# A change to a kernel

A Trainium2 kernel in raw Bass. Each change is traced through the code before it is run; then its result is given, and at the end why.

## The inputs

From the reference program:

~~~python
D_MODEL = 1024
BATCH = 1
SEQ = 512
DEPTH = 1
HEAD_DIM = 64
NSA_HEADS = 8
NSA_KV_HEADS = 2
NSA_GROUP = NSA_HEADS // NSA_KV_HEADS
CMP_BLOCK = 32
CMP_STRIDE = 16
CMP_HIDDEN = 256
SLC_BLOCK = 64
N_SELECT = 16
WINDOW = 512
NSA_Q_BLOCK = 64
N_BRANCH = 3
CONV_CHANNELS = 256
CONV_WIDTH = 31
GLA_HEADS = 4
GLA_KEY_DIM = 128
GLA_VALUE_DIM = 256
GLA_GATE_RANK = 16
GLA_TAU = 16.0
GLA_CHUNK = 64
REL_BUCKETS = 32
REL_MAX_DIST = 128
D_FF = -(-8 * D_MODEL // (3 * 256)) * 256
PLE_DIM = 256
EPS = 1e-6
NEG = -1e30
BIG = 1e30
D_MIX = NSA_HEADS * HEAD_DIM + CONV_CHANNELS + GLA_VALUE_DIM
IN_SPLITS = (
    NSA_HEADS * HEAD_DIM,
    NSA_KV_HEADS * HEAD_DIM, NSA_KV_HEADS * HEAD_DIM,
    NSA_KV_HEADS * HEAD_DIM, NSA_KV_HEADS * HEAD_DIM,
    NSA_KV_HEADS * HEAD_DIM, NSA_KV_HEADS * HEAD_DIM,
    NSA_HEADS * N_BRANCH,
    2 * CONV_CHANNELS,
    GLA_KEY_DIM, GLA_KEY_DIM, GLA_VALUE_DIM,
    GLA_GATE_RANK,
    GLA_VALUE_DIM,
)
D_IN = sum(IN_SPLITS)
def setup_inputs(seed=0):
    out = dict(first_inputs(seed))
    for name, value in second_inputs(seed + 1).items():
        if name != "x":
            out[name + "_2"] = value
    return out
def setup_inputs(seed=0):
    import zlib
    import numpy as np
    out = dict(_drawn_inputs(seed))
    spreads = {}
    factors = {'cmp_pos_k': 24.436,
     'cmp_b1_k': 64.0,
     'cmp_pos_v': 3.146,
     'cmp_b1_v': 8.0,
     'conv_b': 5.1,
     'conv_ln_g': 3.04,
     'conv_ln_b': 8.0,
     'gla_b_alpha': 8.0,
     'gla_norm_g': 3.86,
     'ple_norm_g': 6.85,
     'ctx_2': 3.646,
     'c_ctx_2': 5.158,
     'norm1_g_2': 3.135,
     'norm2_g_2': 15.519,
     'decay_w2_2': 46.031,
     'iclr_a2_2': 7.875,
     'k_k_2': 200.0,
     'k_a_2': 5.39,
     'gn_g_2': 64.0,
     'gn_b_2': 200.0,
     'fourier_g_2': 40.168,
     'ffn_conv_b_2': 38.456}
    for name, (base, spread) in spreads.items():
        noise = np.random.default_rng([zlib.crc32(name.encode()), seed]).standard_normal(out[name].shape)
        drawn = base * np.exp(spread * noise) if base else spread * noise
        out[name] = jnp.asarray(drawn.astype(out[name].dtype))
    for name, factor in factors.items():
        out[name] = (out[name] * factor).astype(out[name].dtype)
    return out
~~~

## The kernel

This version passes the check below. Parts that the changes do not touch are left out, as marked.

~~~python
import math
from contextlib import ExitStack, contextmanager
import numpy as np
import concourse.bass as bass
from concourse import mybir
F32 = mybir.dt.float32
ALU = mybir.AluOpType
ACT = mybir.ActivationFunctionType
AX = mybir.AxisListType
P = 128
D = 1024
KT = D // P
S = 512
CTX = 256
T2 = CTX + S
EPS = 1e-6
NEG = -1e30
NPAIR = 4
QT = S // P
NCMP = S // 16 - 1
CONV_W = 31
FT = 2816 // P
C = 64
NCH = S // C
# ... lines 25 to 31 stand in the diff
_last, _turns = [-1] * NWIDE, [0] * NWIDE
for _n, _c in STREAM:
    UNIT0[_n] = NUNITS
    for _ in range(_c):
        _s = min(range(NWIDE if _n in WIDE else NSLOTS), key=lambda k: _last[k])
        _turns[_s] += 1
        SLOT.append(_s)
        TURN.append(_turns[_s])
        FREED.append(_last[_s] + 1)
        _last[_s] = NUNITS
        NUNITS += 1
HALF = FT // 2
CHUNKS = [(0, 4), (4, 8), (8, 11)]
ADA1 = [2 if _n < 6 else 1 for _n in range(FT)]
def pair_unit(n):
    return UNIT0["ffn1"] + 2 * n + sum(ADA1[:n + 1])
# ... lines 48 to 60 left out
class Steps:
    def __init__(self, eng, sem):
        self.eng, self.sem, self.total, self.index, self.per = eng, sem, 0, None, 0
    def did(self, ins):
        ins.then_inc(self.sem, 1)
        self.total += 1
    def wait(self, engine=None):
        value = self.total if self.index is None else self.index * self.per + self.total
        (engine or self.eng).wait_ge(self.sem, value)
    def did_but(self, n, make):
        value = self.total - n
        self.eng.wait_ge(self.sem, value if self.index is None else self.index * self.per + value)
        self.did(make())
    def link(self, ins):
        self.did(ins)
        self.wait()
    @contextmanager
    def loop(self, n, per):
        with self.eng.Fori(0, n) as i:
            start, self.index, self.per = self.total, i, per
            yield i
            assert self.total - start == per, (self.total - start, per)
        self.index, self.total = None, start + n * per
class Events:
    def __init__(self, sem, tag, orders, alone=()):
        self.sem_of, self.first, self.given = {}, {}, {}
        for engine, order in orders.items():
# ... lines 88 to 106 left out
def build(nc, A, out, upto=99, dump=None):
    with ExitStack() as ctx:
        sem_of = {}
        def sem(name):
            if name not in sem_of:
                sem_of[name] = ctx.enter_context(nc.semaphore(name))
            return sem_of[name]
        SB_COLS = 53200
        mem = ctx.enter_context(nc.sbuf_tensor("mem", [P, SB_COLS], F32))
        psum = ctx.enter_context(nc.psum_tensor("psum", [P, 8, 512], F32))
        ps = [psum[:, b, :] for b in range(8)]
# ... lines 118 to 123 left out
            def take(self, *dims):
                n = int(np.prod(dims))
                assert self.at + n <= self.end, (self.at, n, self.end)
                ap = mem[:, self.at:self.at + n]
                self.at += n
                if len(dims) == 1:
                    return ap
                names = "abcd"[:len(dims)]
                return ap.rearrange(f"p ({' '.join(names)}) -> p {' '.join(names)}",
                                    **dict(zip(names, dims)))
# ... lines 134 to 136 left out
        ring = base.take(4, 8, P)
# ... lines 138 to 142 left out
        hT = base.take(KT, T2)
        sqr = base.take(KT, S)
        mod = base.take(48, 2)
# ... lines 146 to 175 left out
        bias = Region(wn.offset, wn.offset + 8 * S).take(8, S)
# ... lines 177 to 188 left out
        low = [r_att.take(2) for _ in range(2)]
# ... lines 190 to 221 left out
        ring2 = r2.take(NWIDE - NSLOTS, 8, P)
        hX = [hT[:, 0:4, S:T2], hT[:, 4:8, S:T2], r2.take(4, CTX)]
# ... lines 224 to 233 left out
        units_done = sem("units_done")
        landed = [sem(f"landed{j}") for j in range(NWIDE)]
        stage_done = sem("stage_done")
# ... lines 237 to 240 left out
        def stage(f):
            if len(built) < upto:
                built.append(f)
                stages.append([f()])
            return f
        def joined(f):
            if len(built) < upto:
                built.append(f)
                stages[-1].append(f())
            return f
        def run(eng, key, steps):
            for n, parts in enumerate(stages):
                if n:
                    eng.wait_ge(stage_done, 4 * n)
                for part in parts:
                    if key in part:
                        part[key](eng, steps)
                eng.drain().then_inc(stage_done, 1)
        def load(eng, name, dst, src):
            eng.dma_start(dst, src).then_inc(sem("ld_" + CHAINS.get(name, (name,))[0]), 16)
            loaded[name] = True
        def arrived(eng, *names):
            for name in names:
# ... lines 264 to 270 stand in the diff
            for j in range(count):
                unit_landed(pe, u0 + j)
                use(held(u0 + j), j).then_inc(units_done, 1)
        def product(pe, w, rhs, dst, ready=None):
            for k in range(8):
                if ready:
                    ready(pe, k)
                last = pe.matmul(dst, w[:, k, :], rhs(k), start=(k == 0), stop=(k == 7))
            return last
        def linear_pe(pe, u0, count, rhs, bank_free, banks=4, ready=None):
            def use(w, j):
                pe.wait_ge(bank_free, j + 1)
                return product(pe, w, rhs, ps[j % banks], ready)
            per_unit(pe, u0, count, use)
        norms, residuals = [0, 0, None, 0], [0]
        norm_sems = [sem("norm_" + x) for x in ("squared", "added", "summed", "rooted", "scaled", "shifted")]
        def norm(src, dst, g, n=S, shift=None, source=None, pooled=True, before_sum=None, after_sum=None,
                 rows=None, late_rows=None, columns=None, folded=False, order=range(KT)):
            squared, added, summed, rooted, scaled, shifted = norm_sems
# ... lines 290 to 293 left out
            sums = norms[3] = norms[3] + pooled
            def act(eng, steps):
                if r:
                    eng.wait_ge(summed, r)
                else:
                    eng.wait_ge(sem("eps_set"), 1)
                for k in order:
                    if source:
                        source(eng, k)
                    if folded:
                        eng.activation(dst(k), src(k), ACT.Copy, scale=g(k)).then_inc(scaled, 1)
                    eng.activation(sqr[:, k, 0:n], src(k), ACT.Square).then_inc(squared, 1)
                if rows:
                    rows(eng)
                eng.wait_ge(summed, r + 1)
                steps.link(eng.activation(rstd2[:, 0:n], ps[7][:, 0:n], ACT.Ln, scale=1.0 / D, bias=eps))
                eng.activation(rstd[:, 0:n], rstd2[:, 0:n], ACT.Exp, scale=-0.5).then_inc(rooted, 1)
                if late_rows:
                    late_rows(eng)
                if shift is not None:
                    for k in range(KT):
                        eng.wait_ge(scaled, KT * r + k + 1)
                        eng.activation(dst(k), dst(k), ACT.Identity, bias=shift(k)).then_inc(shifted, 1)
            def pool(eng, steps):
# ... lines 318 to 320 left out
                eng.sem_inc(added, 1)
# ... lines 322 to 347 left out
        def normed(order=range(KT)):
            s, n = norms[2]
            def ready(eng, k):
                eng.wait_ge(s, n + order.index(k) + 1)
# ... lines 352 to 390 left out
        def norm1():
            squared, added_, summed, rooted, scaled, shifted = norm_sems
# ... lines 393 to 415 left out
            def sums(eng):
# ... lines 417 to 435 left out
        def front():
            free, swap, blocked, cleared = sem("in1_free"), sem("cmp_swap"), sem("cmp_blocked"), sem("cmp_cleared")
            u0 = UNIT0["in1"]
            ready = normed()
            slot_of = {name: k for k, name in enumerate(SLOTS)}
            def bank(name):
# ... lines 442 to 630 left out
                load(eng, "bias", bias, bias_tiles.rearrange("h p t -> p h t"))
# ... lines 632 to 670 left out
            def dve(eng, steps):
# ... lines 672 to 694 left out
                    eng.tensor_tensor(gl_k, gl_t[2], zT[:, ZGK, :], ALU.mult).then_inc(fr.of("laid"), 1)
# ... lines 696 to 701 left out
                def taps():
                    for m in range(2):
                        eng.memset(cvh[:, m, 0:CONV_W - 1], 0.0)
                        taken(eng, f"ca{m}")
                        steps.did(eng.tensor_tensor(cvh[:, m, CONV_W - 1:CONV_W - 1 + S], zT[:, ZCU + m, :], cvt[:, m, :],
                                                    ALU.mult))
                    steps.wait()
                    for k in range(CONV_W):
                        for m in range(2):
                            w = col("conv_w", 2 * k + m)
                            if k == 0:
                                steps.did(eng.tensor_scalar(cva[:, m, :], cvh[:, m, 0:S], w, col("conv_b", m), ALU.mult, ALU.add))
                                continue
                            tap = lambda: eng.scalar_tensor_tensor(cva[:, m, :], cvh[:, m, k:k + S], w, cva[:, m, :],
                                                                   ALU.mult, ALU.add)
                            if k < CONV_W - 1:
                                steps.did_but(1, tap)
                            else:
                                if m == 0:
                                    steps.wait()
                                tap().then_inc(fr.of("convolved"), 1)
                def states():
# ... lines 724 to 731 left out
                    for n in range(1, NCH - 1):
                        ins = eng.scalar_tensor_tensor(gl_st[:, n + 1, :], gl_st[:, n, :], gl_dn[:, n:n + 1], gl_st[:, n + 1, :],
# ... lines 734 to 945 left out
                def keep(u):
                    n = P if order[u][1] is None else nkeys(u)
                    eng.wait_ge(turned, u + 1)
                    for g in range(2):
                        last = eng.copy(pt[u % 2][g][:, 0:n], ps[4 + g][:, 0:n])
                    last.then_inc(kept, 1)
# ... lines 952 to 1006 left out
        def ada_columns(eng, steps, turn, lo, hi, banks, gained):
            eng.wait_ge(turned_, turn)
            for n, at in enumerate(range(lo, hi, 16)):
                to = min(at + 16, hi)
# ... lines 1011 to 1019 left out
        def residual(tag, rhs, ktiles=8, gate=None, ready=None, primed=False, before=None, after=None):
            free = sem("residual_free")
            u0, per, r = UNIT0[tag], -(-ktiles // 8), 12 * residuals[0]
# ... lines 1023 to 1035 left out
            def dve(eng, steps):
# ... lines 1037 to 1040 left out
                for m in range(8):
                    eng.wait_ge(units_done, u0 + 4 * (per - 1) + m % 4 + 1 + 4 * per * (m // 4))
                    x = xT[:, m, :]
                    if gate is None:
                        ins = eng.tensor_tensor(x, x, ps[m % 4], ALU.add)
                    else:
                        ins = eng.scalar_tensor_tensor(x, ps[m % 4], gate(m), x, ALU.mult, ALU.add)
# ... lines 1048 to 1056 left out
        PAIRED = (0, 4, 1, 5, 2, 6, 3, 7)
        folds = []
        hX_put = sem("f1_x_put")
# ... lines 1060 to 1070 left out
        def lay_weights(eng, done, base, w1, w2, to, nk):
            at = (slice(None), slice(0, nk), slice(None))
            hi = (slice(None), slice(4, 4 + nk), slice(None))
            eng.tensor_tensor(to[:, 0][at], w2[at], w2[hi], ALU.add).then_inc(done, 1)
            eng.tensor_tensor(to[:, 2][at], w1[at], w2[at], ALU.subtract).then_inc(done, 1)
            eng.wait_ge(done, base + 1)
            eng.tensor_tensor(to[:, 1][at], to[:, 0][at], w1[at], ALU.subtract).then_inc(done, 1)
        def lay_last_weights(eng, done, base, w1, to, nk):
            at = (slice(None), slice(0, nk), slice(None))
            eng.wait_ge(done, base + 3)
            eng.tensor_tensor(to[:, 3][at], w1[:, 4:4 + nk, :], to[:, 1][at], ALU.subtract).then_inc(done, 1)
# ... lines 1082 to 1089 left out
        f1_sums = sem("weights_laid")
        weights_laid = [4 * FT]
# ... lines 1092 to 1099 left out
        def out1():
            def after(eng, steps, m):
                if m == 7:
                    lay_tokens(eng, steps, 7)
                    return
                lay_tokens(eng, steps, m)
                if m == 6:
                    pair_sums(eng, 0)
                    pair_last_sum(eng, 0)
# ... lines 1109 to 1112 left out
        def norm_ffn():
            parts, sums, rooted = norm(lambda k: xT[:, k, :], lambda k: hT[:, k, 0:S], lambda k: col("ffn_g", k),
# ... lines 1115 to 1119 left out
        def ffn1():
            made, kept, taken, scaled, silued, multiplied = (sem("f1_" + x) for x in (
                "made", "kept", "taken", "scaled", "silued", "multiplied"))
            ready = normed()
            sums, rooted = folds[-1]
            out_added = added()
            def bank_y(n):
                return ps[n % 2][:, 0:CTX]
            def bank_z(n):
                return ps[2 + n % 2][:, 0:CTX]
            bank_x = ps[6][:, 0:CTX]
            order = [(kind, n) for step in range(FT + 1) for kind, n in
                     (("11", step), ("s1", step), ("s4", step - 1), ("s2", step), ("12", step)) if 0 <= n < FT]
            def after(kind, n):
                return order.index((kind, n)) + 1
            def pe(eng, steps):
                def half(dst, w, rhs, start=True, stop=True, before=None):
                    for k in range(4):
                        if before:
                            before(k)
                        last = eng.matmul(dst, w[:, k, :], rhs(k), start=start and k == 0, stop=stop and k == 3,
                                          skip_group_check=True)
                    return last
# ... lines 1143 to 1148 left out
                def p12(n):
                    if n:
                        eng.wait_ge(taken, 4 * (n - 1) + 1)
                    half(bank_x, held(pair_unit(n))[:, 4:8], lambda k: hT[:, 4 + k, 0:CTX],
                         before=lambda k: ready(eng, 4 + k)).then_inc(made, 1)
# ... lines 1154 to 1159 left out
                def s1(n):
# ... lines 1161 to 1163 left out
                    half(bank_z(n), wsum[:, n % 2, 0], lambda k: hX[0][:, k, :], stop=False,
                         before=lambda k: eng.wait_ge(hX_put, k + 1)).then_inc(made, 1)
                def s2(n):
                    eng.wait_ge(f1_sums, 4 * n + 3)
                    eng.wait_ge(kept, 3 * n + 1)
                    half(bank_y(n), wsum[:, n % 2, 1], lambda k: hX[1][:, k, :], start=False, stop=False,
                         before=lambda k: eng.wait_ge(hX_put, 4 + 3 * k + 1)).then_inc(made, 1)
                def s3(n):
                    eng.wait_ge(f1_sums, 4 * n + 4)
                    eng.wait_ge(kept, 3 * n + 2)
                    half(bank_y(n), wsum[:, n % 2, 2], lambda k: hT[:, k, CTX:S], start=False, stop=False,
                         before=lambda k: eng.wait_ge(hX_put, 4 + 3 * k + 2)).then_inc(units_done, 1)
                def s4(n):
# ... lines 1177 to 1198 left out
            def act(eng, steps):
                load(eng, "pT", pT, A["pT"])
                rows = 0
                for n in range(FT):
# ... lines 1203 to 1222 left out
                    eng.copy(tail, bank_y(n)).then_inc(kept, 1)
# ... lines 1224 to 1230 left out
            def dve(eng, steps):
                def place(n, side):
                    return upT[:, side, :] if n % 2 else actT[:, n // 2 + HALF * side, :]
                def scale(t, r, n, count):
                    eng.wait_ge(taken, count)
                    eng.tensor_tensor(t, t, r, ALU.mult).then_inc(scaled, 1)
                for n in range(FT + 1):
                    m = n - 1
                    if n:
                        eng.wait_ge(kept, 3 * m + 3)
                        eng.wait_ge(made, after("s1", m))
                        eng.tensor_tensor(place(m, 1)[:, CTX:S], bank_z(m), tail, ALU.add).then_inc(taken, 1)
                        eng.wait_ge(units_done, pair_unit(m) + 2)
                        if m == 0:
                            rooted(eng)
                        eng.tensor_tensor(place(m, 1)[:, 0:CTX], bank_y(m), rstd[:, 0:CTX], ALU.mult).then_inc(taken, 1)
# ... lines 1247 to 1249 left out
                        eng.wait_ge(made, after("s4", m))
                        eng.tensor_tensor(place(m, 0)[:, CTX:S], bank_z(m), mid, ALU.add).then_inc(taken, 1)
                        scale(place(m, 0), rstd, m, 4 * m + 4)
                    if n + 1 < FT:
                        pair_sums(eng, n + 1)
                        pair_last_sum(eng, n + 1)
                    if n and m % 2:
                        q = m // 2
                        eng.wait_ge(taken, 4 * m + 3)
                        for side in (1, 0):
                            eng.wait_ge(silued, 2 * q + 2 - side)
                            eng.wait_ge(scaled, 2 * m + 2 - side)
                            g = actT[:, q + HALF * side, :]
                            eng.tensor_tensor(g, g, upT[:, side, :], ALU.mult).then_inc(multiplied, 1)
                    if n == 7:
                        ctx_root(eng, steps)
                    if n < FT:
                        eng.wait_ge(made, after("12", n))
                        eng.wait_ge(kept, 3 * n + 1)
                        eng.tensor_tensor(place(n, 0)[:, 0:CTX], bank_x, head, ALU.add).then_inc(taken, 1)
            def pool(eng, steps):
                for q in range(HALF):
# ... lines 1272 to 1278 stand in the diff
            pairs_done[0] += 4
            u0 = UNIT0[tag]
            p1, u2, u3 = work
            a, b, c, d = (ps[k] for k in banks)
            lo, hi = slice(0, CTX), slice(CTX, S)
            def unit(j):
                return u0 + per * j + per - 2
            def pe(eng, steps):
                for j in range(12):
                    m, (k0, k1) = j // 3, CHUNKS[j % 3]
                    u, to = unit(j), sums[:, j % 2]
                    first, last_ = j % 3 == 0, j % 3 == 2
                    def part(dst, w, rhs, opens, closes):
                        for k in range(k1 - k0):
                            ins = eng.matmul(dst, w[:, k, :], rhs(k0 + k), start=opens and first and k == 0,
                                             stop=closes and last_ and k == k1 - k0 - 1,
                                             skip_group_check=True)
# ... lines 1296 to 1299 left out
                    if j == 0 and before:
                        before(eng)
                    if between:
                        between(eng, j)
                    if m == 0:
                        eng.wait_ge(act_laid, laid + 4 * k1)
                    unit_landed(eng, u)
                    freed(2)
                    if first and m:
                        eng.wait_ge(kept, r + m)
                    part(a[:, lo], held(u), lambda k: low(k)[:, lo], True, False)
                    ins = part(a[:, hi], held(u)[:, 4:8], lambda k: high(k)[:, lo], False, True)
                    if last_:
                        ins.then_inc(made, 1)
                    freed(4)
                    eng.wait_ge(summed, s0 + 4 * j + 3)
                    part(b[:, lo], to[:, 1], lambda k: extras[:, 1, k, :], True, False)
                    ins = part(b[:, hi], to[:, 2], lambda k: low(k)[:, hi], False, True)
                    if last_:
                        ins.then_inc(made, 1)
                    freed(10)
                    eng.wait_ge(summed, s0 + 4 * j + 4)
                    part(c[:, lo], to[:, 0], lambda k: extras[:, 0, k, :], True, False).then_inc(units_done, 1)
                    ins = part(c[:, hi], to[:, 3], lambda k: high(k)[:, hi], False, True)
                    if last_:
                        ins.then_inc(made, 1)
                    freed(11)
                    unit_landed(eng, u + 1)
                    part(d[:, lo], held(u + 1)[:, 4:8], lambda k: extras[:, 2, k, :], True, True).then_inc(units_done, 1)
            def weights(eng, j):
                n = CHUNKS[j % 3][1] - CHUNKS[j % 3][0]
                unit_landed(eng, unit(j))
                unit_landed(eng, unit(j) + 1)
                if j >= 2:
                    eng.wait_ge(units_done, unit(j - 2) + 2)
                lay_weights(eng, summed, s0 + 4 * j, held(unit(j)), held(unit(j) + 1), sums[:, j % 2], n)
                lay_last_weights(eng, summed, s0 + 4 * j, held(unit(j)), sums[:, j % 2], n)
            def dve(eng, steps):
                def add(x, src, m):
                    if gate:
                        eng.scalar_tensor_tensor(x, src, gate(m), x, ALU.mult, ALU.add).then_inc(taken, 1)
# ... lines 1341 to 1346 stand in the diff
                    m = j // 3
                    t = 11 * (r + m)
                    x, y = xT[:, m, :], xT[:, m + 4, :]
                    eng.wait_ge(made, 3 * (r + m) + 1)
                    eng.wait_ge(kept, r + m + 1)
                    add(x[:, lo], a[:, lo], m)
                    eng.wait_ge(taken, t + 1)
                    add(x[:, lo], a[:, hi], m)
                    if j < 11:
                        weights(eng, j + 1)
                    eng.wait_ge(made, 3 * (r + m) + 2)
                    eng.tensor_tensor(u2, b[:, lo], p1, ALU.add).then_inc(taken, 1)
                    eng.wait_ge(taken, t + 3)
                    eng.tensor_tensor(u3, b[:, hi], u2, ALU.add).then_inc(taken, 1)
                    add(x[:, hi], u2, m)
                    eng.wait_ge(taken, t + 4)
                    add(y[:, hi], u3, m + 4)
                    add(y[:, lo], u3, m + 4)
                    eng.wait_ge(made, 3 * (r + m) + 3)
                    eng.wait_ge(taken, t + 5)
                    add(x[:, hi], c[:, lo], m)
# ... lines 1368 to 1371 left out
                    eng.wait_ge(units_done, unit(j) + 2)
                    add(y[:, lo], d[:, lo], m + 4)
            def copy(eng, m):
                eng.wait_ge(made, 3 * (r + m) + 1)
                if r + m:
                    eng.wait_ge(taken, 11 * (r + m - 1) + 3)
                eng.copy(p1, a[:, lo]).then_inc(kept, 1)
# ... lines 1379 to 1382 left out
        def down1():
            def between(eng, j):
                ada_units(eng, 28 + j, 1)
            def before(eng):
                eng.wait_ge(sem("f1_taken"), 4 * (FT - 1) + 1)
            pe, dve, copy, source, weights = paired_residual(
# ... lines 1389 to 1406 left out
        def norm_ple():
# ... lines 1408 to 1413 left out
            parts, sums, rooted = norm(lambda k: xT[:, k, :], lambda k: hT[:, k, CTX:T2], lambda k: col("ple_g", k),
# ... lines 1415 to 1418 left out
        def ple_project():
            u0 = UNIT0["pleproj"]
# ... lines 1421 to 1435 left out
        def ple_gate():
            rescaled, sig, mixed = sem("pg_rescaled"), sem("pg_sig"), sem("pg_mixed")
            squared, added_, summed, rooted, scaled, shifted, fin_rooted, fin_put = (sem("fin_" + x) for x in (
                "squared", "added", "summed", "rooted", "scaled", "shifted", "rooted2", "put"))
            u0 = UNIT0["ple"]
            at = (0, 2, 3, 6, 8, 10, 12, 14)
            between = ((40,), (), (41, 42), (43,), (44,), (45,), (46,), (47,))
            ready = normed(PAIRED)
# ... lines 1444 to 1570 left out
        def project2():
            free, free_ctx, tapped = sem("in2_free"), sem("in2_free_ctx"), sem("in2_tapped")
            scaled_, squared, summed, logged, rooted, made = (sem("kk_" + x) for x in (
                "scaled", "squared", "summed", "logged", "rooted", "made"))
            folded = sem("fo_folded")
            u0 = UNIT0["in2"]
            ready = normed()
# ... lines 1578 to 1584 left out
            def pieces(m):
                q, hp = m // 4, m % 4
                dst = (rC, kC, vC)[q]
                lo = 0 if q == 0 else 4
# ... lines 1589 to 1712 left out
        def mix():
# ... lines 1714 to 1717 left out
            GROUPS = [("a", 0), ("a", 1), ("w", 0), ("a", 2), ("w", 1), ("a", 3), ("w", 2), ("w", 3)]
# ... lines 1719 to 1868 left out
        def rwkv():
# ... lines 1870 to 2191 left out
            def act(eng, steps):
# ... lines 2193 to 2203 left out
                def keep(n, d, it):
                    s, q = st_[d], e[d]
                    eng.wait_ge(q["made"], 10 * it + n + 1)
                    eng.copy(split(s["Z"]), heads(E_[d])).then_inc(q["kept"], 1)
# ... lines 2208 to 2322 left out
        gcen = Region(kka[0].offset, kka[0].offset + 4 * S).take(4, S)
# ... lines 2324 to 2330 left out
        def rwkv_out():
# ... lines 2332 to 2338 left out
            def act(eng, steps):
# ... lines 2340 to 2349 left out
                for hp in range(4):
                    eng.activation(groot[hp], groot[hp], ACT.Exp, scale=-0.5).then_inc(e.of("rooted"), 1)
            def pe(eng, steps):
                for hp in range(4):
                    eng.matmul(chunked(ps[hp]), ones64, sig[0][:, 4:12, hp, :], start=True, stop=True).then_inc(e.of("mean"), 1)
                for hp in range(4):
                    eng.wait_ge(*e("squared", hp + 1))
                    eng.matmul(ps[4 + hp], ones64, gsq[:, hp, :], start=True, stop=True).then_inc(e.of("summed"), 1)
                for hp in range(4):
                    eng.wait_ge(*e("keyed", hp + 1))
                    eng.wait_ge(*e("centred", hp + 1))
# ... lines 2361 to 2363 left out
                eng.wait_ge(*e("gate", 1))
                for hp in range(4):
                    eng.wait_ge(*e("logged", hp + 1))
                    eng.matmul(ps[4 + hp], g2w[:, hp * P:(hp + 1) * P], gsig, start=True, stop=True).then_inc(e.of("gated"), 1)
            def dve(eng, steps):
                for hp in range(4):
                    eng.wait_ge(*e("mean", hp + 1))
                    eng.scalar_tensor_tensor(chunked(gcen[:, hp, :]), chunked(ps[hp]), -1.0 / 64, sig[0][:, 4:12, hp, :],
                                             ALU.mult, ALU.add).then_inc(e.of("centred"), 1)
# ... lines 2373 to 2376 left out
                eng.wait_ge(*e("centred", 4))
                for hp in range(4):
# ... lines 2379 to 2381 left out
                    steps.did(eng.tensor_tensor(chunked(rwT[:, hp, :]), chunked(ps[hp]), vC[:, 4:12, hp, :], ALU.mult))
                    steps.link(eng.scalar_tensor_tensor(g, g, col("gn_g", hp), groot[hp], ALU.mult, ALU.mult))
                    steps.link(eng.scalar_tensor_tensor(rwT[:, hp, :], g, col("gn_b", hp), rwT[:, hp, :], ALU.add, ALU.add))
                    eng.wait_ge(*e("gated", hp + 1))
                    eng.tensor_tensor(rwT[:, hp, :], rwT[:, hp, :], ps[4 + hp], ALU.mult).then_inc(e.of("read_out"), 1)
                    eng.wait_ge(*e("read_out", hp + 1))
                    eng.sem_inc(sem("residual_free"), 1)
                arrived(eng, "x_back")
            rw_ready.append(e("read_out", 0))
            return dict(act=act, pe=pe, dve=dve)
        @joined
        def out2():
            s, n = rw_ready[0]
            def ready(eng, k):
                if k >= 4:
                    eng.wait_ge(s, n + k - 3)
            return residual("out2", lambda k: fT[:, k, :] if k < 4 else rwT[:, k - 4, :], gate=lambda m: mod[:, 16 + m, 0:1],
                            ready=ready, primed=True)
# ... lines 2400 to 2496 stand in the diff
                source(eng, k)
            down2_added.append(added)
            return dict(pe=pe, dve=dve)
        @joined
        def norm_final2():
            return norm(lambda k: xT[:, k, :], lambda k: xT[:, k, :], lambda k: col("fin2_g", k), source=down2_added[0],
                        order=PAIRED)
        named = dict(locals())
        @block.tensor
        def _(eng):
            run(eng, "pe", Steps(eng, sem("pe_steps")))
        @block.vector
        def _(eng):
            run(eng, "dve", Steps(eng, sem("dve_steps")))
        @block.scalar
        def _(eng):
            run(eng, "act", Steps(eng, sem("act_steps")))
        @block.gpsimd
        def _(eng):
            run(eng, "pool", Steps(eng, sem("pool_steps")))
        @block.sync
        def _(eng):
            for f in first_loads:
                f(eng, None)
# ... lines 2521 to 2526 stand in the diff
            if out is not None:
                scaled, n0 = norms[2]
                for k in range(KT):
                    eng.wait_ge(scaled, n0 + k + 1)
                    eng.dma_start(out[:, k, :], xT[:, k, :]).then_inc(sem("stored"), 16)
            eng.wait_ge(stage_done, 4 * len(stages))
            for n, (name, dst) in enumerate(dump or []):
                eng.dma_start(dst, named[name]).then_inc(sem("dumped"), 16)
            if out is not None:
                eng.wait_ge(sem("stored"), 16 * KT)
            if dump:
                arrived(eng, *loaded)
                eng.wait_ge(sem("dumped"), 16 * len(dump))
def _paired(w, rows):
    w = w.reshape(FT, P, 8, P)[list(rows)].transpose(2, 0, 1, 3)
    units = np.zeros((4, 3, 2, P, 8, P), np.float32)
    for c, (lo, hi) in enumerate(CHUNKS):
        for side in range(2):
            for half in range(2):
                units[:, c, side, :, 4 * half:4 * half + hi - lo] = \
# ... lines 2547 to 2559 left out
def layout(x):
# ... lines 2561 to 2579 left out
    units["ple"] = _tiles(g["ple_w_gate"][0])
    ada = g["ada_w_2"][0].reshape(4, 2, P, 12, 512).transpose(3, 0, 2, 1, 4).reshape(48, P, 8, P)
    at = np.cumsum([0] + ADA1)
# ... lines 2583 to 2585 left out
    ple = list(units["ple"])
# ... lines 2587 to 2621 left out
    before, upto = s < t, s <= t
# ... lines 2623 to 2657 left out
~~~

## The check

Each version is built for the chip and then run in the instruction-level simulator with its race detector on. The run must end, and the outputs must be finite and agree with the reference within bounds. A version can fail by a data race, a semaphore race, a deadlock, NaN or inf, wrong values, a read of memory that it has not written, or a refusal by the build. The simulator fills memory that was never written with NaN and refuses most reads of bytes that still belong to an earlier tile.

## Change 1, to the kernel above

~~~diff
--- before.py
+++ after.py
@@ -25,7 +25,7 @@
 TOEP = 639
 STREAM = [("in1", 17), ("out1", 8), ("ffn1", 2 * FT + 28), ("down1", 36), ("pleproj", 2),
           ("ple", 16), ("in2", 19), ("out2", 8), ("ffn2", 2 * FT), ("down2", 24)]
-WIDE = ("ffn1", "down1", "pleproj", "ple")
+WIDE = ("ffn1", "down1", "pleproj", "ple", "ffn2", "down2")
 NSLOTS, NWIDE = 4, 6
 UNIT0, NUNITS = {}, 0
 SLOT, TURN, FREED = [], [], []
@@ -264,7 +264,9 @@
                 chain, count = CHAINS.get(name, (name, LOADS.get(name, 1)))
                 eng.wait_ge(sem("ld_" + chain), 16 * count)
         def held(n):
-            return ring[:, SLOT[n]] if SLOT[n] < NSLOTS else ring2[:, SLOT[n] - NSLOTS]
+            if SLOT[n] < NSLOTS:
+                return ring[:, SLOT[n]]
+            return (ring2 if n < UNIT0["ffn2"] else ring3)[:, SLOT[n] - NSLOTS]
         def unit_landed(eng, n):
             eng.wait_ge(landed[SLOT[n]], 16 * TURN[n])
         def per_unit(pe, u0, count, use):
@@ -1272,7 +1274,8 @@
                     eng.wait_ge(multiplied, 2 * q + 2)
                     lay_products(eng, 4 * q, actT[:, q, :], actT[:, q + HALF, :], actX[:, :, q, :])
             return dict(pe=pe, act=act, dve=dve, pool=pool)
-        def paired_residual(tag, per, low, high, extras, laid, sums, work, banks, before=None, between=None, gate=None):
+        def paired_residual(tag, per, low, high, extras, laid, sums, work, banks, before=None, between=None, gate=None,
+                            ahead=1):
             made, taken, kept = (sem("paired_" + x) for x in ("made", "taken", "kept"))
             summed, s0, r = f1_sums, weights_laid[0], pairs_done[0]
             weights_laid[0] += 48
@@ -1341,6 +1344,10 @@
                     else:
                         eng.tensor_tensor(x, x, src, ALU.add).then_inc(taken, 1)
                 for j in range(12):
+                    if j + 1 < ahead:
+                        continue
+                    if j + 1 == ahead > 1:
+                        eng.wait_ge(summed, s0 + 4 * ahead)
                     if j % 3 < 2:
                         weights(eng, j + 1)
                         continue
@@ -2400,97 +2407,199 @@
         @joined
         def norm_ffn2():
             return norm(lambda k: xT[:, k, :], lambda k: hT[:, k, 0:S], lambda k: gains[:, 2, k:k + 1], source=added(),
-                        rows=lambda eng: eng.sem_inc(sem("f2_free"), 4),
                         shift=lambda k: mod[:, 24 + k, 0:1])
         r11 = base.remainder()
         act2T = r11.take(FT, S)
-        pad = r11.take(4, 10, 66)
-        cacc = r11.take(4, 8, 64)
-        csil = r11.take(2, S)
         act2X = r11.take(3, HALF, CTX)
+        hX2 = hX[:2] + [r11.take(4, CTX)]
+        cacc = r11.take(2, 2, 8, 64)
+        csil = r11.take(S)
+        parts2 = [r11.take(CTX) for _ in range(3)]
+        r11.at = gcen.offset + 4 * S
         wsum2 = r11.take(2, 4, 4, P)
-        down2_work = [r11.take(CTX) for _ in range(3)]
+        ring3 = r11.take(NWIDE - NSLOTS, 8, P)
+        parts2 += [r11.take(CTX) for _ in range(5)]
+        head2, mid2, tail2, five2 = (parts2[2 * k:2 * k + 2] for k in range(4))
+        down2_work = [hX2[2][:, k, :] for k in range(3)]
         down2_first, down2_added = [], []
         fcw = cols[:, COL0["fc_w"]:COL0["fc_w"] + 396].rearrange("p (k t) -> p k t", k=9)
         fcb = cols[:, COL0["fc_b"]:COL0["fc_b"] + 44]
         @joined
         def ffn2():
-            free, padded, convolved, silued, conv_used, used = (sem("f2_" + x) for x in (
-                "free", "padded", "convolved", "silued", "conv_used", "used"))
-            u0 = UNIT0["ffn2"]
-            NI = FT // 2
+            made, kept, taken, centred, convolved, silued, gated = (sem("f2_" + x) for x in (
+                "made", "kept", "taken", "centred", "convolved", "silued", "gated"))
+            u0, hx0, s0 = UNIT0["ffn2"], 4 * KT // 2, weights_laid[0]
+            weights_laid[0] += 4 * (FT - 1)
             ready = normed()
+            lo, hi = slice(0, CTX), slice(CTX, S)
+            def bank_y(n):
+                return ps[n % 3]
+            def bank_z(n):
+                return ps[3 + n % 3]
+            def bank_x(n):
+                return ps[6 + n % 2][:, lo]
+            kinds = ("11", "s1", "s2", "12", "s4")
+            def after(kind, n):
+                return 5 * (n - 1) + kinds.index(kind) + 1
             def pe(eng, steps):
-                linear_pe(eng, u0, 2 * FT, lambda k: hT[:, k, 0:S], free, ready=ready)
+                def half(dst, w, rhs, start=True, stop=True):
+                    for k in range(4):
+                        last = eng.matmul(dst, w[:, k, :], rhs(k), start=start and k == 0, stop=stop and k == 3,
+                                          skip_group_check=True)
+                    return last
+                unit_landed(eng, u0)
+                product(eng, held(u0), lambda k: hT[:, k, 0:S], bank_z(0), ready).then_inc(units_done, 1)
+                unit_landed(eng, u0 + 1)
+                product(eng, held(u0 + 1), lambda k: hT[:, k, 0:S], bank_y(0)).then_inc(units_done, 1)
+                for n in range(1, FT):
+                    u, y, z, ws = u0 + 2 * n, bank_y(n), bank_z(n), wsum2[:, n % 2]
+                    summed = s0 + 4 * (n - 1)
+                    unit_landed(eng, u)
+                    if n >= 3:
+                        eng.wait_ge(convolved, 2 * (n - 3) + 2)
+                    half(y[:, lo], held(u), lambda k: hT[:, k, lo], stop=False).then_inc(made, 1)
+                    eng.wait_ge(f1_sums, summed + 1)
+                    eng.wait_ge(hX_put, hx0 + 4)
+                    half(z[:, hi], ws[:, 0], lambda k: hX2[0][:, k, :], stop=False).then_inc(made, 1)
+                    eng.wait_ge(f1_sums, summed + 3)
+                    eng.wait_ge(hX_put, hx0 + 8)
+                    eng.wait_ge(kept, 4 * (n - 1) + 1)
+                    half(y[:, lo], ws[:, 1], lambda k: hX2[1][:, k, :], start=False, stop=False).then_inc(made, 1)
+                    if n >= 3:
+                        eng.wait_ge(taken, 3 * (n - 3) + 2)
+                    half(bank_x(n), held(u)[:, 4:8], lambda k: hT[:, 4 + k, lo]).then_inc(made, 1)
+                    eng.wait_ge(f1_sums, summed + 4)
+                    eng.wait_ge(hX_put, hx0 + 16)
+                    eng.wait_ge(kept, 4 * (n - 1) + 3)
+                    half(y[:, lo], ws[:, 2], lambda k: hT[:, k, hi], start=False, stop=False).then_inc(units_done, 1)
+                    half(z[:, hi], ws[:, 3], lambda k: hT[:, 4 + k, hi], start=False).then_inc(made, 1)
+                    unit_landed(eng, u + 1)
+                    eng.wait_ge(kept, 4 * (n - 1) + 4)
+                    half(y[:, lo], held(u + 1)[:, 4:8], lambda k: hX2[2][:, k, :], start=False).then_inc(units_done, 1)
             def act(eng, steps):
-                def grids(i, f):
-                    for j in (2 * f, 2 * f + 1):
-                        eng.wait_ge(units_done, u0 + 4 * i + j + 1)
-                        eng.wait_ge(conv_used, 4 * i + j + 1)
-                        eng.copy(pad[:, j, 1:9, 1:65], ps[j].rearrange("p (y x) -> p y x", y=8)).then_inc(padded, 1)
-                        eng.wait_ge(padded, 4 * i + j + 1)
-                        eng.sem_inc(free, 1)
-                def silu(i, f):
-                    eng.wait_ge(convolved, 4 * i + 2 * f + 1)
-                    eng.wait_ge(used, 2 * i + f + 1)
-                    eng.activation(csil[:, f, :], cacc[:, 2 * f].rearrange("p y x -> p (y x)"), ACT.Silu,
-                                   bias=fcb[:, bass.ds(2 * i + f, 1)]).then_inc(silued, 1)
-                grids(0, 0)
-                with eng.Fori(0, NI - 1) as i:
-                    for f in range(2):
-                        grids(i + f, 1 - f)
-                        silu(i, f)
-                grids(NI - 1, 1)
-                silu(NI - 1, 0)
-                silu(NI - 1, 1)
+                def centre(n):
+                    for side, bank in ((0, bank_z(n)), (1, bank_y(n))):
+                        if n == 0:
+                            eng.wait_ge(units_done, u0 + side + 1)
+                        else:
+                            eng.wait_ge(taken, 3 * (n - 1) + 2 + side)
+                        if n >= 2:
+                            eng.wait_ge(gated, n - 1)
+                        eng.activation(cacc[:, n % 2, side].rearrange("p y x -> p (y x)"), bank, ACT.Copy,
+                                       scale=fcw[:, 4, n + FT * side:n + FT * side + 1]).then_inc(centred, 1)
+                def silu(n):
+                    eng.wait_ge(convolved, 2 * n + 1)
+                    if n:
+                        eng.wait_ge(gated, n)
+                    eng.activation(csil, cacc[:, n % 2, 0].rearrange("p y x -> p (y x)"), ACT.Silu,
+                                   bias=fcb[:, n:n + 1]).then_inc(silued, 1)
+                def keep(to, src, n):
+                    if n >= 3:
+                        eng.wait_ge(taken, 3 * (n - 3) + 3)
+                    eng.copy(to[n % 2], src).then_inc(kept, 1)
+                for n in range(1, FT):
+                    eng.wait_ge(made, after("11", n))
+                    keep(head2, bank_y(n)[:, lo], n)
+                    centre(n - 1)
+                    eng.wait_ge(made, after("s1", n))
+                    keep(five2, bank_z(n)[:, hi], n)
+                    if n >= 2:
+                        silu(n - 2)
+                    eng.wait_ge(made, after("s2", n))
+                    keep(mid2, bank_y(n)[:, lo], n)
+                    eng.wait_ge(units_done, u0 + 2 * n + 1)
+                    keep(tail2, bank_y(n)[:, lo], n)
+                centre(FT - 1)
+                silu(FT - 2)
+                silu(FT - 1)
             def dve(eng, steps):
-                def taps(i, f):
-                    for j in (2 * f, 2 * f + 1):
-                        eng.wait_ge(padded, 4 * i + j + 1)
-                    for tap in range(9):
-                        for j in (2 * f, 2 * f + 1):
-                            w = fcw[:, tap, bass.ds(2 * i + f + FT * (j % 2), 1)]
-                            src = pad[:, j, tap // 3:tap // 3 + 8, tap % 3:tap % 3 + 64]
-                            if tap == 0:
-                                steps.did(eng.tensor_scalar(cacc[:, j], src, w, None, ALU.mult))
+                def tokens():
+                    for q in range(4):
+                        ready(eng, q)
+                        eng.tensor_tensor(hX2[0][:, q, :], hT[:, q, hi], hT[:, q, lo], ALU.subtract).then_inc(hX_put, 1)
+                    for q in range(4):
+                        ready(eng, 4 + q)
+                        eng.wait_ge(hX_put, hx0 + q + 1)
+                        eng.tensor_tensor(hX2[1][:, q, :], hT[:, 4 + q, hi], hX2[0][:, q, :], ALU.subtract)\
+                           .then_inc(hX_put, 1)
+                    for q in range(4):
+                        eng.wait_ge(hX_put, hx0 + 4 + q + 1)
+                        eng.tensor_tensor(hX2[2][:, q, :], hT[:, 4 + q, lo], hX2[1][:, q, :], ALU.subtract)\
+                           .then_inc(hX_put, 1)
+                    eng.wait_ge(units_done, u0 + 2)
+                    for q in range(4):
+                        eng.tensor_tensor(hT[:, q, hi], hT[:, 4 + q, hi], hT[:, q, hi], ALU.subtract).then_inc(hX_put, 1)
+                def quarters(n):
+                    y, z = bank_y(n), bank_z(n)
+                    eng.wait_ge(kept, 4 * (n - 1) + 3)
+                    eng.wait_ge(made, after("s4", n))
+                    eng.tensor_tensor(z[:, hi], z[:, hi], mid2[n % 2], ALU.add).then_inc(taken, 1)
+                    eng.tensor_tensor(z[:, lo], bank_x(n), head2[n % 2], ALU.add).then_inc(taken, 1)
+                    eng.wait_ge(kept, 4 * (n - 1) + 4)
+                    eng.wait_ge(units_done, u0 + 2 * n + 2)
+                    eng.tensor_tensor(y[:, hi], five2[n % 2], tail2[n % 2], ALU.add).then_inc(taken, 1)
+                def gate(n):
+                    eng.wait_ge(convolved, 2 * n + 2)
+                    eng.wait_ge(silued, n + 1)
+                    eng.scalar_tensor_tensor(act2T[:, n, :], cacc[:, n % 2, 1].rearrange("p y x -> p (y x)"),
+                                             fcb[:, FT + n:FT + n + 1], csil, ALU.add, ALU.mult).then_inc(gated, 1)
+                def convolve(n, between):
+                    taps = [tap for tap in range(9) if tap != 4]
+                    for t, tap in enumerate(taps):
+                        dy, dx = tap // 3 - 1, tap % 3 - 1
+                        to = (slice(None), slice(max(0, -dy), 8 - max(0, dy)), slice(max(0, -dx), 64 - max(0, dx)))
+                        of = (slice(None), slice(max(0, dy), 8 + min(0, dy)), slice(max(0, dx), 64 + min(0, dx)))
+                        for side, bank in ((0, bank_z(n)), (1, bank_y(n))):
+                            acc = cacc[:, n % 2, side][to]
+                            src = bank.rearrange("p (y x) -> p y x", y=8)[of]
+                            w = fcw[:, tap, n + FT * side:n + FT * side + 1]
+                            def add():
+                                return eng.scalar_tensor_tensor(acc, src, w, acc, ALU.mult, ALU.add)
+                            if t == 0:
+                                eng.wait_ge(centred, 2 * n + side + 1)
+                                steps.did(add())
+                            elif tap == 8:
+                                eng.wait_ge(steps.sem, steps.total - 1 + side)
+                                add().then_inc(convolved, 1)
                             else:
-                                steps.did_but(1, lambda: eng.scalar_tensor_tensor(cacc[:, j], src, w, cacc[:, j],
-                                                                                  ALU.mult, ALU.add))
-                    steps.wait()
-                    eng.sem_inc(conv_used, 2)
-                    eng.sem_inc(convolved, 2)
-                def gated(i, f):
-                    eng.wait_ge(silued, 2 * i + f + 1)
-                    eng.scalar_tensor_tensor(act2T[:, bass.ds(2 * i + f, 1), :].rearrange("p a t -> p (a t)"),
-                                             cacc[:, 2 * f + 1].rearrange("p y x -> p (y x)"),
-                                             fcb[:, bass.ds(FT + 2 * i + f, 1)], csil[:, f, :], ALU.add, ALU.mult)\
-                       .then_inc(used_dve, 1)
-                    eng.wait_ge(used_dve, 2 * i + f + 1)
-                    eng.sem_inc(used, 1)
-                steps.link(eng.memset(pad, 0.0))
-                eng.sem_inc(conv_used, 4)
-                eng.sem_inc(used, 2)
-                taps(0, 0)
-                with steps.loop(NI - 1, 36) as i:
-                    for f in range(2):
-                        taps(i + f, 1 - f)
-                        gated(i, f)
-                down2_first[0](eng)
-                taps(NI - 1, 1)
-                gated(NI - 1, 0)
-                gated(NI - 1, 1)
+                                steps.did_but(1, add)
+                        if t in between:
+                            between[t]()
+                tokens()
+                for n in range(FT):
+                    between = {}
+                    if n:
+                        between[2] = lambda: gate(n - 1)
+                    if n + 1 < FT:
+                        between[5] = lambda: quarters(n + 1)
+                    convolve(n, between)
+                gate(FT - 1)
             def pool(eng, steps):
-                for i in range(NI):
-                    eng.wait_ge(used_dve, 2 * i + 2)
+                def products(i):
+                    eng.wait_ge(gated, 2 * i + 2)
                     lay_products(eng, 4 * (HALF + i), act2T[:, 2 * i, :], act2T[:, 2 * i + 1, :], act2X[:, :, i, :])
-            used_dve = sem("f2_act")
+                for n in range(1, FT):
+                    u = u0 + 2 * n
+                    unit_landed(eng, u)
+                    unit_landed(eng, u + 1)
+                    if n >= 3:
+                        eng.wait_ge(made, after("s4", n - 2))
+                    lay_weights(eng, f1_sums, s0 + 4 * (n - 1), held(u), held(u + 1), wsum2[:, n % 2], 4)
+                    lay_last_weights(eng, f1_sums, s0 + 4 * (n - 1), held(u), wsum2[:, n % 2], 4)
+                    if n >= 5 and n % 2:
+                        products((n - 5) // 2)
+                for j in range(2):
+                    eng.wait_ge(made, after("s4", FT - 2 + j))
+                    down2_first[0](eng, j)
+                for i in range(HALF - 2, HALF):
+                    products(i)
             return dict(pe=pe, act=act, dve=dve, pool=pool)
         @joined
         def down2():
             pe, dve, copy, source, weights = paired_residual(
                 "down2", 2, lambda k: act2T[:, 2 * k, :], lambda k: act2T[:, 2 * k + 1, :], act2X, 4 * HALF, wsum2, down2_work,
-                (4, 5, 7, 6), gate=lambda m: mod[:, 40 + m, 0:1])
-            down2_first.append(lambda eng: weights(eng, 0))
+                (1, 4, 7, 6), gate=lambda m: mod[:, 40 + m, 0:1], ahead=2)
+            down2_first.append(weights)
             def added(eng, k):
                 if k < 4:
                     copy(eng, k)
@@ -2521,6 +2630,8 @@
             for n in range(1, NUNITS):
                 if n == UNIT0["ffn1"]:
                     eng.wait_ge(stage_done, 4)
+                if n == UNIT0["ffn2"]:
+                    eng.wait_ge(stage_done, 8)
                 if FREED[n]:
                     eng.wait_ge(units_done, FREED[n])
                 eng.dma_start(held(n), units[n]).then_inc(landed[SLOT[n]], 16)
~~~

### Trace

1. The diff, in order.
   - `WIDE` gains "ffn2" and "down2", so those units use six slots. `held` sends slots 4 and 5 to `ring3` from `UNIT0["ffn2"]` on.
   - `paired_residual` gets `ahead`. DVE skips the weights another engine lays and waits `summed` at `s0 + 4 * ahead`.
   - `norm_ffn2` drops the `f2_free` increment.
   - `r11` is laid out anew, with a jump to `gcen.offset + 4 * S`.
   - `ffn2` becomes a seven-product scheme for n = 1..21: banks `ps[n % 3]`, `ps[3 + n % 3]`, `ps[6 + n % 2]`; semaphores made, kept, taken, centred, convolved, silued, gated; Pool lays weights.
   - `down2` uses banks (1, 4, 7, 6) in place of (4, 5, 7, 6), with `ahead=2`.
   - Sync waits `stage_done` 8 before ffn2 units.

2. Is the algebra right? `lay_weights` and `lay_last_weights` give S1 = a21+a22, S3 = a11-a21, S2 = S1-a11 and S4 = a12-S2. `tokens` gives T1 = b12-b11, T2 = b22-T1, -T4 = b21-T2 and T3 = b22-b12. Bank y collects P1 (head), +P6 (mid), +P7 (tail), then a22·(-T4), which is c21. Bank z hi holds P5 (five) plus S4·b22, and adding mid gives c12. z lo = a12·b21 + head = c11, and y hi = five + tail = c22. Unit 2n is side 0 and 2n+1 side 1, as before. Values agree.

3. Token counts: `hx0 = 4 * KT // 2` = 16. ffn1's waits reach 4+3·3+3 = 16 puts, so the base agrees. hT's hi columns are overwritten only after `units_done` u0+2, when both plain products are finished.

4. Does `f1_sums` mix writers? Its base is 88 + 48 = 136 at ffn2, 84 more give 220, and that is down2's `s0`. Pool lays down2's j = 0 and 1, and DVE starts j = 2 after `s0 + 8`. The increments have distinct turns. Pool's own chained reads wait on `base + 1` and `base + 3`, as the Trainium skill (GPSIMD Engine Reference) demands, since successive Pool instructions do not order the cores.

5. Banks inside ffn2. PE's order for `made` is 11, s1, s2, 12, s4, matching `after`. At n = 1, s2 waits kept 1 (head read), s3 and s4 wait kept 3 (five and mid read), and the last product waits kept 4. At n = 3, `convolved` 2 frees ps[0] and ps[3], and `taken` 2 frees ps[7], which bank_x(1) held. `centre` reads z before DVE's first tap on it, through `centred` 2n+1, and y through 2n+2. Bits: starts on y and z hi clear flags only; later products accumulate on the columns PE wrote. This closes.

6. Does anything wait in a circle? At n = 1, `convolve(0)` needs centred 1, from ACT after head(1), which needs only product 11. `quarters(1)` needs kept 3 and 4 and s4, none of which depends on later DVE work. In the middle, n = 10, ACT's `silu(8)` waits convolved 17, and conv(8) needs gate(7) with silu(7), issued at n = 9. At the end, `centre(21)` waits gated 20, supplied inside convolve(20), and `silu(21)` waits gated 21, supplied inside convolve(21). No cycle appears.

7. Convolution ordering: sides alternate, so `did_but(1, add)` waits for the previous add on the same accumulator. Tap 8 waits `steps.total - 1` for side 0 and `steps.total` for side 1. The slices at tap 0 are rows 1..7 from 0..6, columns 1..63 from 0..62, equal in size. Each DVE operation has at most one PSUM tensor input.

8. Space: `r11` before the jump takes 11264+8448+1024+2048+512+768 = 24064 columns; after it wsum2 4096, ring3 2048 and parts 1280. The offsets of `base` and `kka` are left out, so neither the fit nor the disjointness can be totalled. The stage boundaries behind `stage_done` 8 and the other buffers of `rwkv_out` near ring3 are also left out; no conclusion rests on them. Pool's first wsum2 writes follow its part in norm_ffn2, hence out2's additions for m = 0 to 6.

9. The handover to down2. Is ps[1] free when PE writes `part(a[:, lo], ...)` at j = 0? Bank y(19) is ps[19 % 3] = ps[1], read by `convolve(19)`. PE's last wait on `convolved`, at n = 21, is 2·18+2 = 38, which covers conv(18) only. Before `a`, PE waits `act_laid` at laid+16 (products 0..3, gated 8, long met) and a landed unit. Through `kept` 83 and 84 it also follows ACT's `silu(19)`, which waits convolved 39: side 0 of conv(19). Side 1's last tap carries convolved 40 and reads ps[1] after that. No wait of PE reaches 40, directly or through ACT.

10. The same question for ps[7], bank `c`. bank_x(21) is ps[6 + 1] = ps[7]. DVE reads it in `quarters(21)`, `z[:, lo] = bank_x(n) + head2`, issued in `convolve(20)` at t = 5; its increment is taken 3·20+2 = 62. PE's last wait on `f2_taken` is 3·18+2 = 56. Before `part(c[:, lo], ...)` at j = 0, PE waits `summed` s0+4. Pool provides that in `down2_first[0](eng, 0)` after `made` for s4 of n = 20, unit landings, and earlier products needing gated 18. ACT's keeps at n = 21 wait taken 57 and its centre(20) reaches 60. None reaches 62.

11. Could `freed` close it? Its definition is among the left-out lines. Its arguments 2, 4, 10 and 11 match the per-block positions of the eleven `paired_taken` increments at which a, b, c and d were read. DVE begins its down2 increments only after all of ffn2's DVE work, and PE at j = 0 cannot wait on those without blocking the block they read. So it can refer only to earlier `paired_taken` counts.

12. The other two banks: ps[4] as `b` was z(19), and its last reader carries convolved 39, which silu(19) passes on to PE. ps[6] as `d` was bank_x(20), read in quarters(20), which centre(20) covers. These are ordered. Previously ffn2 used only ps[0..3], so down2's first banks had no such reader.

13. Weighing: the values, counters and progress of ffn2 hold. Two PE writes at down2's start, to ps[1] against conv(19)'s last side-1 tap and to ps[7] against quarters(21), have no ordering edge. The Trainium skill (PSUM) states that hardware does not arbitrate such bank accesses. The ps[7] case could also overwrite a value not yet read, but the unordered access itself is met first. The forecast is a data race on PSUM; the hidden layout is a lesser uncertainty.

Verdict before the run: it fails with a data race (chance of passing: 20 in 100).

### Result

The version failed with a data race.

~~~text
PsumBankConflict: PSUM bank conflict (core 0): PE WRITE(psum) and the earlier DVE READ(psum) both use PSUM bank 1, partitions 0-31, and nothing orders them: the earlier instruction is DVE instruction #1816 and engine PE is only synchronized with DVE instructions through #1815.
Prior Instruction I-13859 : DVE TensorScalarPtr wait:S[dve_steps]>=625 out=[dt.float32@mem_set+42982:[[53200, 128], [64, 7], [1, 63]]] in=[dt.float32@psum_set+577:[[4096, 128], [64, 7], [1, 63]], dt.float32@mem_set+5172:[[53200, 128], [1, 1]], dt.float32@mem_set+42982:[[53200, 128], [64, 7], [1, 63]]] op0=AluOpType.mult reverse0=False op1=AluOpType.add reverse1=False apply_transpose=False is_tensor_scalar_addr=False is_scalar_tensor_tensor=True is_tensor_tensor_scan=False negate_second_output=False  update:S[f2_convolved]++1
Current Instruction I-10045 :  PE Matmult wait:S[landed0]>=672 out=[dt.float32@psum_set+512:[[4096, 128], [1, 256]]] in=[dt.float32@mem_set+20710:[[53200, 128], [1, 256]], dt.float32@mem_set:[[53200, 128], [1, 128]]] start_tensor_calc=True stop_tensor_calc=False tile_size=(128, 128) tile_position=(0, 0) 
~~~

## Trying a fix

Step 9 found this. Bank 1 is `bank_y(19)`; DVE #1816 (I-13859) is the last side-1 tap of `convolve(19)`, which carries `f2_convolved` 40. PE's I-10045 opens `a` there, synchronized only through #1815. Step 10's unordered bank 7 needs `f2_taken` 62 too.

~~~diff
--- before.py
+++ after.py
@@ -2597,7 +2597,10 @@
         @joined
         def down2():
+            def before(eng):
+                eng.wait_ge(sem("f2_convolved"), 2 * (FT - 3) + 2)
+                eng.wait_ge(sem("f2_taken"), 3 * (FT - 2) + 2)
             pe, dve, copy, source, weights = paired_residual(
                 "down2", 2, lambda k: act2T[:, 2 * k, :], lambda k: act2T[:, 2 * k + 1, :], act2X, 4 * HALF, wsum2, down2_work,
-                (1, 4, 7, 6), gate=lambda m: mod[:, 40 + m, 0:1], ahead=2)
+                (1, 4, 7, 6), before=before, gate=lambda m: mod[:, 40 + m, 0:1], ahead=2)
             down2_first.append(weights)
             def added(eng, k):
~~~

PE now starts `down2` only after `convolve(19)` and the bank 7 read of `quarters(21)`; the same counts cover banks 4 and 6. Both counts are reached without any `down2` product: `quarters(21)` needs only ffn2's products and ACT's keeps, so no circle arises. The remaining risk is a fault in `down2` or `norm_final2` that the stopped run never reached, such as the handover of weights from Pool to DVE. That risk looks modest. Chance of passing: 85 in 100.

The patched version passed the check.

The pass confirms both waits together. No run tested either alone, so the bank 7 wait is not proven needed, and the patched version was not run on a chip. The patch cures the fault but orders more than needed: 62 is needed only before `part(c[:, lo], ...)`, yet `before` also holds `a` and `b` for it. That gives up their overlap with `convolve(20)` up to `quarters(21)`; a hook just before `c` would keep it.

## Why change 1 failed

The rule comes from the message and from the Trainium skill's page on PSUM: two engines that use one bank and quadrant need an order between them. Before the change `down2` opened on banks 4 and 5, which `ffn2` did not use, so no reader from the previous phase stood in the way.

Results on a chip can be harmed: the page says overlapping accesses raise a collision error and readers mostly get wrong data, and PE could also overwrite values not yet read.

The trace in hindsight. The forecast was right, and step 9 decided it. Step 10's second pair is ordered by the patched version too, though no run shows it failing.

Step 4 claims too much of the page it cites. That page demands a wait where a different core wrote the partitions read, and the operands of `lay_weights` and `lay_last_weights` all cover the same 128 partitions, so each core reads back its own output. Step 3's "ffn1's waits reach 4+3·3+3 = 16" goes beyond the printed waits, which end at 4 + 3·3 + 2 = 15; the rest is in left-out lines. Step 8's ordering of Pool "hence out2's additions" and step 11's reading of `freed` also rest on left-out lines. The pass of the patched version settles, for the simulator only, step 8's doubts about space and overlap, as the patch leaves those lines alone.

To carry over. When a change gives a following phase PSUM banks that the previous phase still reads, find each bank's last access there and check that the writer's waits, directly or through other engines, reach that access's own increment or one ordered after it, not the one before it.
